# A change to a kernel

A Trainium2 kernel in raw Bass. Each change is traced through the code before it is run; then its result is given, and at the end why.

## The inputs

From the reference program:

~~~python
D_MODEL = 1024
BATCH = 1
SEQ = 2048
DEPTH = 2
CHUNK = 64
Q_BLOCK = 128
ROPE_THETA = 10000.0
EPS = 1e-6
DIFF_HEADS = 4
DIFF_HEAD_DIM = 64
DIFF_V_DIM = 2 * DIFF_HEAD_DIM
DIFF_QK = DIFF_HEADS * 2 * DIFF_HEAD_DIM
DIFF_WIDTH = DIFF_HEADS * DIFF_V_DIM
POOL_WINDOWS = (2, 4, 8, 16)
POOL_GROUPS = len(POOL_WINDOWS)
POOL_WIDTH = D_MODEL // 2
POOL_GROUP_DIM = POOL_WIDTH // POOL_GROUPS
AB_WIDTH = DIFF_WIDTH + POOL_WIDTH
AB_IN = 2 * DIFF_QK + DIFF_WIDTH + POOL_WIDTH + AB_WIDTH
SWA_HEADS = 16
SWA_KV_HEADS = 2
SWA_GROUP = SWA_HEADS // SWA_KV_HEADS
SWA_HEAD_DIM = 64
SWA_WIDTH = SWA_HEADS * SWA_HEAD_DIM
SWA_KV = SWA_KV_HEADS * SWA_HEAD_DIM
SWA_WINDOW = 128
WINDOW_CHUNKS = SWA_WINDOW // CHUNK
C_IN = SWA_WIDTH + 2 * SWA_KV + SWA_WIDTH
N_EVEN = (DEPTH + 1) // 2
N_ODD = DEPTH // 2
kernel_name = "hybrid_diffattn_pool_swa_sandwich"
_drawn_inputs = setup_inputs
def setup_inputs(seed: int = 0) -> dict:
    key = jax.random.key(seed)
    ks = jax.random.split(key, 12)
    f32 = jnp.float32
    nrm = lambda k, shape, s: jax.random.normal(k, shape, f32) * s
    return {
        "x": nrm(ks[0], (BATCH, SEQ, D_MODEL), 1.0),
        "norm_pre": 1.0 + nrm(ks[1], (DEPTH, D_MODEL), 0.05),
        "norm_post": 1.0 + nrm(ks[2], (DEPTH, D_MODEL), 0.05),
        "ab_w_in": nrm(ks[3], (N_EVEN, D_MODEL, AB_IN), D_MODEL ** -0.5),
        "ab_w_out": nrm(ks[4], (N_EVEN, AB_WIDTH, D_MODEL), AB_WIDTH ** -0.5),
        "diff_lambda": nrm(ks[5], (N_EVEN, 4, DIFF_HEAD_DIM), 0.1),
        "diff_subln": 1.0 + nrm(ks[6], (N_EVEN, DIFF_V_DIM), 0.05),
        "pool_w": nrm(ks[7], (N_EVEN, POOL_GROUPS, POOL_GROUP_DIM, POOL_GROUP_DIM), POOL_GROUP_DIM ** -0.5),
        "pool_scale": 1.0 + nrm(ks[8], (N_EVEN, POOL_WIDTH), 0.1),
        "c_w_in": nrm(ks[9], (N_ODD, D_MODEL, C_IN), D_MODEL ** -0.5),
        "c_w_out": nrm(ks[10], (N_ODD, SWA_WIDTH, D_MODEL), SWA_WIDTH ** -0.5),
        "c_sinks": nrm(ks[11], (N_ODD, SWA_HEADS), 0.5),
    }
def setup_inputs(seed=0):
    import zlib
    import numpy as np
    out = dict(_drawn_inputs(seed))
    spreads = {}
    factors = {'c_sinks': 8.0}
    for name, (base, spread) in spreads.items():
        noise = np.random.default_rng([zlib.crc32(name.encode()), seed]).standard_normal(out[name].shape)
        drawn = base * np.exp(spread * noise) if base else spread * noise
        out[name] = __import__('jax').numpy.asarray(drawn.astype(out[name].dtype))
    for name, factor in factors.items():
        out[name] = (out[name] * factor).astype(out[name].dtype)
    return out
~~~

## The kernel

This version passes the check below. Parts that the changes do not touch are left out, as marked.

~~~python
from contextlib import ExitStack
import numpy as np
import concourse.bass as bass
from concourse import mybir
F32 = mybir.dt.float32
F32R = mybir.dt.float32r
ALU = mybir.AluOpType
ACT = mybir.ActivationFunctionType
AX = mybir.AxisListType
P = 128
SEQ = 2048
DM = 1024
KT = DM // P
TT = SEQ // P
# ... lines 15 to 19 left out
HD = 64
# ... lines 21 to 55 left out
def phase_constants(nc, c, a):
    with ExitStack() as ctx:
# ... lines 58 to 91 left out
        def _(dve):
# ... lines 93 to 95 left out
            dve.tensor_tensor(lam_prod[:], lam_in[:, 0:4:2], lam_in[:, 1:4:2], ALU.mult).then_inc(step, 1)
            dve.wait_ge(step, 1)
            dve.reduce_sum(lam_sum[:], lam_prod[:], AX.X).then_inc(step, 1)
            dve.tensor_scalar(c.subln[:], subln_in[:], 1.0 - LAMBDA_INIT, None, ALU.mult)
# ... lines 100 to 108 left out
def norm_and_transpose(nc, c, src, gain, hn_hi, hn_lo):
    with ExitStack() as ctx:
        def sb(name, shape, dt=F32):
            return ctx.enter_context(nc.sbuf_tensor(name, shape, dt))
        def sem(name):
            return c.semaphore(nc, ctx, (name))
# ... lines 115 to 125 left out
        scaled = [sem(f"x_scaled{b}") for b in range(2)]
# ... lines 127 to 130 left out
        tiles = src.rearrange("(t p) d -> t p d", p=P)
# ... lines 132 to 136 left out
        def _(sp):
            sp.dma_start(g[:], bcast_row(gain, DM)).then_inc(g_loaded, 16)
            for b in range(2):
                sp.dma_start(x[b][:], tiles[b]).then_inc(x_loaded[b], 16)
            with sp.Fori(0, TT // 2 - 1) as i:
                for b in range(2):
                    sp.wait_ge(scaled[b], i + 1)
                    sp.dma_start(x[b][:], tiles[2 * i + 2 + b]).then_inc(x_loaded[b], 16)
        @block.scalar
        def _(act):
# ... lines 147 to 165 left out
            last = TT // 2 - 1
            stats(1, last, 4 * last + 2)
            evacuate(0, last, 2 * last)
            evacuate(1, last, 2 * last + 1)
        @block.vector
        def _(dve):
            def scale(b, i):
                dve.wait_ge(rstd_ready[b], i + 1)
                dve.wait_ge(turned[b], i + 1)
                dve.scalar_tensor_tensor(xs[b][:], x[b][:], rstd[b][:], g[:], ALU.mult, ALU.mult
                                         ).then_inc(scaled[b], 1)
# ... lines 177 to 184 left out
            dve.scalar_tensor_tensor(xs[0][:], x[0][:], rstd[0][:], g[:], ALU.mult, ALU.mult).then_inc(scaled[0], 1)
            dve.wait_ge(rstd_ready[1], 1)
            dve.scalar_tensor_tensor(xs[1][:], x[1][:], rstd[1][:], g[:], ALU.mult, ALU.mult).then_inc(scaled[1], 1)
            with dve.Fori(0, TT // 2 - 1) as i:
                for b in range(2):
                    evacuate(b, i, 2 * i + b)
                    dve.wait_ge(rstd_ready[b], i + 2)
                    dve.scalar_tensor_tensor(xs[b][:], x[b][:], rstd[b][:], g[:], ALU.mult, ALU.mult
                                             ).then_inc(scaled[b], 1)
            last = TT // 2 - 1
            for b in range(2):
                evacuate(b, last, 2 * last + b)
        @block.tensor
        def _(pe):
            def turn(b, i):
                pe.wait_ge(scaled[b], i + 1)
# ... lines 201 to 210 left out
def in_projection(nc, name, c, w, hn_hi, hn_lo, parts, out, load=None):
    groups = sum(2 * n for n, _, _ in parts)
    w_groups = w.rearrange("(k p) n -> p k n", p=P)
    with ExitStack() as ctx:
        def sb(nm, shape, dt=F32):
            return ctx.enter_context(nc.sbuf_tensor(f"{name}_{nm}", shape, dt))
        def sem(nm):
            return c.semaphore(nc, ctx, (f"{name}_{nm}"))
# ... lines 219 to 235 left out
        def walk(eng, step, first=0):
            done, ropes = 0, 0
            for at, (pairs, even, odd) in enumerate(parts):
                looped = pairs - 1 if at == len(parts) - 1 else pairs
                turned = [kind in ("query", "rope") for kind in (even, odd)]
                per = sum(turned)
                def pair(i, last):
                    for b, kind in enumerate((even, odd)):
                        m = done // 2 + i
                        r = ropes + per * i + (b if turned[0] else 0)
                        step(2 * m + b, m, b, r, kind, last)
# ... lines 247 to 256 left out
        def _(sp):
# ... lines 258 to 272 left out
            def step(n, m, b, r, kind, last):
                if not last:
# ... lines 275 to 286 left out
        def _(act):
# ... lines 288 to 296 left out
            def step(n, m, b, r, kind, last):
# ... lines 298 to 300 left out
                        act.wait_ge(stored[s], 16 * (n + 1))
                        act.activation(stage[s][:], c.bank[4 * b + s][:],
                                       ACT.Silu if kind == "silu" else ACT.Copy).then_inc(bank_free[b], 1)
                if not last:
                    act.wait_ge(product[b], 4 * m + 4)
                    split(m + 1, b)
            walk(act, step)
        @block.gpsimd
        def _(pool):
            pool.sem_inc(roped, 2)
            def split(m, b):
                pool.wait_ge(hi_ready[b], m + 1)
                pool.tensor_tensor(w_lo[b][:], w_raw[b][:], w_hi[b][:].bitcast(F32), ALU.subtract
                                   ).then_inc(lo_ready[b], 1)
            split(0, 0)
            split(0, 1)
            def step(n, m, b, r, kind, last):
                if kind in ("query", "rope"):
                    for s in range(NSB):
                        pool.wait_ge(bank_free[b], 4 * m + s + 5)
                        pool.wait_ge(stored[s], 16 * (n + 1))
                        pool.tensor_tensor(stage[s][:], direct[s % 2][:], rotated[s % 2][:], ALU.add
                                           ).then_inc(roped, 1)
                if not last:
                    split(m + 1, b)
            walk(pool, step)
        @block.vector
        def _(dve):
            dve.wait_ge(tables, 32)
            def step(n, m, b, r, kind, last):
                if kind not in ("query", "rope"):
                    return
                for s in range(NSB):
                    dve.wait_ge(product[b], 4 * m + s + 1)
                    dve.wait_ge(roped, 4 * r + s + 1)
                    bank = c.bank[4 * b + s]
                    tok = slice(s * SB, (s + 1) * SB)
                    factor = HD ** -0.5 if kind == "query" else 1.0
                    dve.scalar_tensor_tensor(direct[s % 2][:], bank[:], factor, cos[:, tok], ALU.mult, ALU.mult)
                    for src, dst in ((0, 32), (32, 0), (64, 96), (96, 64)):
                        rot = dve.scalar_tensor_tensor(rotated[s % 2][dst:dst + 32, :], bank[src:src + 32, :], factor,
                                                       sin[src:src + 32, tok], ALU.mult, ALU.mult)
                    rot.then_inc(bank_free[b], 1)
            walk(dve, step)
        @block.tensor
        def _(pe):
            def step(n, m, b, r, kind, last):
                pe.wait_ge(lo_ready[b], m + 1)
                for s in range(NSB):
                    pe.wait_ge(bank_free[b], 4 * m + s + 1)
                    tok = slice(s * SB, (s + 1) * SB)
                    for k in range(KT):
                        bank = c.bank[4 * b + s][:]
                        pe.matmul(bank, w_hi[b][:, k], hn_hi[:, k, tok], start=(k == 0), stop=False)
                        pe.matmul(bank, w_hi[b][:, k], hn_lo[:, k, tok], start=False, stop=False)
                        mm = pe.matmul(bank, w_lo[b][:, k], hn_hi[:, k, tok], start=False, stop=(k == KT - 1))
                    mm.then_inc(product[b], 1)
            if load is not None:
                for s in range(NSB):
                    pe.wait_ge(hn_loaded[s], 64)
            walk(pe, step)
def differential_attention(nc, c, proj, o_out):
    CH = 512
    STEPS = 2 * TT // 2
    UNITS = 2 * TT
    def chunks(u):
        keys = (u % TT + 1) * P
# ... lines 368 to 373 stand in the diff
    for u in range(UNITS + 2):
        if u % 2 == 1 and u // 2 + 1 < STEPS:
            turn_of["v", u // 2 + 1] = turns
            turns += 1
        if u >= 2:
            for n in range(len(chunks(u - 2))):
                turn_of[u - 2, n] = turns
                turns += 1
    with ExitStack() as ctx:
        def sb(name, shape, dt=F32):
            return ctx.enter_context(nc.sbuf_tensor("da_" + name, shape, dt))
        def sem(name):
            return c.semaphore(nc, ctx, ("da_" + name))
        raw_k = [sb(f"raw_k{r}", [P, 2, 2 * P]) for r in range(2)]
        raw_q = [sb(f"raw_q{r}", [P, 2, 2 * P]) for r in range(2)]
        raw_v = [sb(f"raw_v{r}", [P, 2 * P]) for r in range(2)]
        k_stack = [sb(f"k_stack{h}", [P, 2, SEQ], F32R) for h in range(2)]
        k_take = [sb(f"k_take{r}", [P, 2, 2 * P]) for r in range(2)]
        q_hi = [sb(f"q_hi{r}", [P, 2, 2 * P], F32R) for r in range(2)]
        q_lo = [sb(f"q_lo{r}", [P, 2, 2 * P], F32R) for r in range(2)]
        v_hi = [sb(f"v_hi{h}", [P, TT, P], F32R) for h in range(2)]
        v_lo = [sb(f"v_lo{h}", [P, TT, P], F32R) for h in range(2)]
        probs = [sb(f"probs{r}", [P, 2, SEQ]) for r in range(3)]
        wt_hi = [sb(f"wt_hi{r}", [P, TT, 2 * P], F32R) for r in range(2)]
        wt_lo = [sb(f"wt_lo{r}", [P, TT, 2 * P], F32R) for r in range(2)]
        o_stage = [sb(f"o_stage{r}", [P, 2 * P]) for r in range(2)]
        neg_max = [sb(f"neg_max{r}", [P, 2, 4]) for r in range(2)]
        sums = [sb(f"sums{r}", [P, 2, 4]) for r in range(2)]
        least = [sb(f"least{r}", [P, 2]) for r in range(2)]
        shift = [sb(f"shift{r}", [P, 2, 4]) for r in range(2)]
        factor = [sb(f"factor{r}", [P, 2, 4]) for r in range(2)]
        part = [sb(f"part{r}", [P, 2, 4]) for r in range(2)]
        total = [sb(f"total{r}", [P, 2]) for r in range(2)]
        inverse = [sb(f"inverse{r}", [P, 2]) for r in range(2)]
        weight = [sb(f"weight{r}", [P, 2, 4]) for r in range(2)]
        raw_loaded = [sem(f"raw_loaded{r}") for r in range(2)]
        split_hi = sem("split_hi")
        split_lo = sem("split_lo")
        scores = sem("scores")
        maxed = sem("maxed")
        exped = sem("exped")
        shifted = sem("shifted")
        factored = sem("factored")
# ... lines 417 to 422 stand in the diff
        turned_lo = sem("turned_lo")
        output = sem("output")
        staged = sem("staged")
        stored = [sem(f"stored{r}") for r in range(2)]
        sp_passed, pool_passed = sem("sp_passed"), sem("pool_passed")
        block = ctx.enter_context(nc.Block())
        s_bank, t_bank, o_bank = c.bank[0:4], c.bank[4:6], c.bank[6:8]
        LOADS = 80
        STATS = sum(3 if len(chunks(u)) > 1 else 1 for u in range(UNITS))
        stat_base = [sum(3 if len(chunks(v)) > 1 else 1 for v in range(u)) for u in range(UNITS + 1)]
        long_units = [u for u in range(UNITS) if len(chunks(u)) > 1]
        @block.sync
        def _(sp):
            for r in range(2):
                sp.sem_inc(stored[r], 16)
            with sp.Fori(0, 2) as i:
                def load(g):
                    h, j, r = g // 8, g % 8, g % 2
                    tok = slice(j * 2 * P, (j + 1) * 2 * P)
                    head = 2 * i + h
                    for half in range(2):
                        rows = slice(half * HD, (half + 1) * HD)
                        for dst, first in ((raw_k, G0["k"]), (raw_q, G0["q"])):
                            sp.dma_start(dst[r][rows], proj[first + head].rearrange("(m p) t -> p m t", m=2)[:, :, tok]
                                         ).then_inc(raw_loaded[r], 16)
                    sp.dma_start(raw_v[r][:], proj[G0["v"] + head, :, tok]).then_inc(raw_loaded[r], 16)
                def store(g):
                    h, j = g // 8, g % 8
                    sp.wait_ge(staged, STEPS * i + g + 1)
                    sp.sem_inc(sp_passed, 1)
                    sp.dma_start(o_out[2 * i + h, :, j * 2 * P:(j + 1) * 2 * P], o_stage[g % 2][:]
                                 ).then_inc(stored[g % 2], 16)
                load(0)
                load(1)
                for g in range(2, STEPS + 4):
                    if g < STEPS:
                        sp.wait_ge(split_lo, STEPS * i + g - 1)
                        sp.sem_inc(sp_passed, 1)
                        sp.wait_ge(turned, turns * i + turn_of["v", g - 2] + 1)
                        sp.sem_inc(sp_passed, 1)
                        load(g)
                    if g >= 4:
                        store(g - 4)
            for r in range(2):
                sp.wait_ge(stored[r], 16 * (STEPS + 1))
        @block.gpsimd
        def _(pool):
            with pool.Fori(0, 2) as i:
                def split(g):
                    h, j, r = g // 8, g % 8, g % 2
                    tok = slice(j * 2 * P, (j + 1) * 2 * P)
                    pool.wait_ge(split_hi, STEPS * i + g + 1)
                    pool.tensor_tensor(q_lo[r][:], raw_q[r][:], q_hi[r][:].bitcast(F32), ALU.subtract)
                    pool.tensor_tensor(k_stack[h][:, :, tok], raw_k[r][:], k_take[r][:], ALU.subtract
                                       ).then_inc(split_lo, 1)
                split(0)
                for u in range(UNITS + 1):
                    if u % 2 == 1 and u // 2 + 1 < STEPS:
                        split(u // 2 + 1)
                    if u >= 1:
                        v = u - 1
# ... lines 484 to 492 stand in the diff
            with act.Fori(0, 2) as i:
                def split(g):
                    h, j, r = g // 8, g % 8, g % 2
                    tok = slice(j * 2 * P, (j + 1) * 2 * P)
                    act.wait_ge(raw_loaded[r], LOADS * (STEPS // 2) * i + LOADS * (g // 2 + 1))
                    if g >= 2:
                        act.wait_ge(scores, 2 * CHUNKS * i + 2 * chunk_base[2 * g - 2])
                    act.activation(q_hi[r][:], raw_q[r][:], ACT.Copy)
                    act.activation(k_take[r][:].bitcast(F32R), raw_k[r][:], ACT.Copy, scale=c.lower[:]).then_inc(split_hi, 1)
                def values_hi(g):
                    t = turn_of["v", g]
                    act.wait_ge(turned, turns * i + t + 1)
                    act.activation(v_hi[g // 8][:, 2 * (g % 8):2 * (g % 8) + 2, :],
                                   t_bank[t % 2][:, 0:2 * P].rearrange("p (k n) -> p k n", n=P), ACT.Copy
                                   ).then_inc(turned_hi, 1)
                def factors(u):
                    if len(chunks(u)) > 1:
                        act.wait_ge(shifted, len(long_units) * i + long_units.index(u) + 1)
                        act.activation(factor[u % 2][:, :, 0:len(chunks(u))], shift[u % 2][:, :, 0:len(chunks(u))],
                                       ACT.Exp).then_inc(factored, 1)
                def exponentials(u, n):
                    at, keys = chunks(u)[n]
                    for m in range(2):
                        s = 2 * (chunk_base[u] + n) + m
                        if n == 0 and m == 0 and u >= 3:
                            last = len(chunks(u - 3)) - 1
                            act.wait_ge(turned, turns * i + turn_of[u - 3, last] + 1)
                        act.wait_ge(maxed, 2 * CHUNKS * i + s + 1)
                        act.activation(probs[u % 3][:, m, at:at + keys], s_bank[s % 4][:, 0:keys], ACT.Exp,
                                       bias=neg_max[u % 2][:, m, n:n + 1], accum_out=sums[u % 2][:, m, n:n + 1]
                                       ).then_inc(exped, 1)
                def weights_hi(u, n):
                    at, keys = chunks(u)[n]
                    t = turn_of[u, n]
                    if n == 0 and u % 2 == 0 and u >= 4:
                        act.wait_ge(output, STEPS * i + u // 2 - 1)
                    act.wait_ge(turned, turns * i + t + 1)
                    act.activation(wt_hi[u // 2 % 2][:, at // P:(at + keys) // P, (u % 2) * P:(u % 2 + 1) * P],
                                   t_bank[t % 2][:, 0:keys].rearrange("p (k n) -> p k n", n=P), ACT.Copy
                                   ).then_inc(turned_hi, 1)
                def take_output(g):
                    act.wait_ge(output, STEPS * i + g + 1)
                    act.wait_ge(stored[g % 2], 16 * (STEPS // 2) * i + 16 * (g // 2 + 1))
                    act.activation(o_stage[g % 2][:], o_bank[g % 2][:, 0:2 * P], ACT.Copy).then_inc(staged, 1)
                split(0)
                values_hi(0)
                for u in range(UNITS + 2):
# ... lines 540 to 554 stand in the diff
            with dve.Fori(0, 2) as i:
                def values_lo(g):
                    t = turn_of["v", g]
                    tiles = slice(2 * (g % 8), 2 * (g % 8) + 2)
                    dve.wait_ge(turned_hi, turns * i + t + 1)
                    dve.tensor_tensor(v_lo[g // 8][:, tiles, :], t_bank[t % 2][:, 0:2 * P].rearrange("p (k n) -> p k n", n=P),
                                      v_hi[g // 8][:, tiles, :].bitcast(F32), ALU.subtract).then_inc(turned_lo, 1)
                def chain(ins, u, n):
                    ins.then_inc(stat, 1)
                    dve.wait_ge(stat, STATS * i + stat_base[u] + n)
                def weights(u):
                    r, k = u % 2, len(chunks(u))
                    dve.wait_ge(exped, 2 * CHUNKS * i + 2 * chunk_base[u + 1])
                    if k > 1:
                        dve.wait_ge(factored, len(long_units) * i + long_units.index(u) + 1)
                        for m in range(2):
                            both = dve.tensor_tensor_reduce(out=part[r][:, m, 0:k], in0=factor[r][:, m, 0:k],
                                                            in1=sums[r][:, m, 0:k], scale=1.0, scalar=0.0, op0=ALU.mult,
                                                            op1=ALU.add, accum_out=total[r][:, m:m + 1])
                        both.then_inc(stat, 1)
                    yield
                    if k > 1:
                        dve.wait_ge(stat, STATS * i + stat_base[u] + 2)
                        dve.reciprocal(inverse[r][:], total[r][:]).then_inc(stat, 1)
                    else:
                        dve.reciprocal(inverse[r][:], sums[r][:, :, 0]).then_inc(stat, 1)
                    yield
                    dve.wait_ge(stat, STATS * i + stat_base[u] + (3 if k > 1 else 1))
                    if k > 1:
                        for m in range(2):
                            w = dve.tensor_scalar(weight[r][:, m, 0:k], factor[r][:, m, 0:k], inverse[r][:, m:m + 1],
                                                  c.lam[:, m:m + 1], ALU.mult, ALU.mult)
                    else:
                        w = dve.tensor_tensor(weight[r][:, :, 0], inverse[r][:], c.lam[:], ALU.mult)
                    w.then_inc(weighted, 1)
                    yield
                def maxima(u, n):
                    at, keys = chunks(u)[n]
                    for m in range(2):
                        s = 2 * (chunk_base[u] + n) + m
                        dve.wait_ge(scores, 2 * CHUNKS * i + s + 1)
                        dve.tensor_reduce(neg_max[u % 2][:, m, n:n + 1], s_bank[s % 4][:, 0:keys], AX.X, ALU.max,
                                          negate=True).then_inc(maxed, 1)
                def shifts(u):
                    r, k = u % 2, len(chunks(u))
                    if k > 1:
                        dve.wait_ge(maxed, 2 * CHUNKS * i + 2 * chunk_base[u + 1])
                        chain(dve.tensor_reduce(least[r][:], neg_max[r][:, :, 0:k], AX.X, ALU.min), u, 1)
                        dve.tensor_tensor(shift[r][:, :, 0:k], least[r][:].unsqueeze(2).to_broadcast([P, 2, k]),
# ... lines 604 to 612 stand in the diff
                def weights_lo(u, n):
                    at, keys = chunks(u)[n]
                    t = turn_of[u, n]
                    where = (slice(None), slice(at // P, (at + keys) // P), slice((u % 2) * P, (u % 2 + 1) * P))
                    dve.wait_ge(turned_hi, turns * i + t + 1)
                    dve.tensor_tensor(wt_lo[u // 2 % 2][where], t_bank[t % 2][:, 0:keys].rearrange("p (k n) -> p k n", n=P),
                                      wt_hi[u // 2 % 2][where].bitcast(F32), ALU.subtract).then_inc(turned_lo, 1)
                values_lo(0)
                for u in range(UNITS + 2):
# ... lines 622 to 628 stand in the diff
                    if u >= 2:
# ... lines 630 to 643 stand in the diff
                def turn_bank(t):
                    if t >= 2:
                        pe.wait_ge(turned_lo, turns * i + t - 1)
                def turn_values(g):
                    t = turn_of["v", g]
                    pe.wait_ge(raw_loaded[g % 2], LOADS * (STEPS // 2) * i + LOADS * (g // 2 + 1))
                    turn_bank(t)
                    for k in range(2):
                        tr = pe.transpose(t_bank[t % 2][:, k * P:(k + 1) * P], raw_v[g % 2][:, k * P:(k + 1) * P], c.ident[:])
                    tr.then_inc(turned, 1)
                def score(u, n):
                    h, g = u // TT, u // 2
                    at, keys = chunks(u)[n]
                    queries = slice((u % 2) * P, (u % 2 + 1) * P)
                    if n == 0 and u % 2 == 0:
                        pe.wait_ge(split_lo, STEPS * i + g + 1)
                    for m in range(2):
                        s = 2 * (chunk_base[u] + n) + m
                        if s >= 4:
                            pe.wait_ge(exped, 2 * CHUNKS * i + s - 3)
                        bank = s_bank[s % 4]
                        keys_moving = k_stack[h][:, m, at:at + keys]
                        pe.matmul(bank[:, 0:keys], q_hi[g % 2][:, m, queries], keys_moving, start=True, stop=False)
                        if at + keys == (u % TT + 1) * P:
                            pe.matmul(bank[:, keys - HD:keys], c.mask_q[:], c.mask_k[:], start=False, stop=False)
                        pe.matmul(bank[:, 0:keys], q_lo[g % 2][:, m, queries], keys_moving, start=False, stop=True
                                  ).then_inc(scores, 1)
# ... lines 671 to 696 stand in the diff
                        turn_values(u // 2 + 1)
                    for n in range(4):
                        if u >= 2 and n < len(chunks(u - 2)):
# ... lines 700 to 708 stand in the diff
    with ExitStack() as ctx:
        def sb(name, shape, dt=F32):
            return ctx.enter_context(nc.sbuf_tensor("pl_" + name, shape, dt))
        def sem(name):
            return c.semaphore(nc, ctx, ("pl_" + name))
        u = [sb(f"u{r}", [P, PAD + SEQ]) for r in range(2)]
        run = [sb(f"run{r}", [P, PAD + SEQ]) for r in range(2)]
        diff = [sb(f"diff{r}", [P, SEQ]) for r in range(2)]
        d_hi = [sb(f"d_hi{r}", [P, SEQ], F32R) for r in range(2)]
        d_lo = [sb(f"d_lo{r}", [P, SEQ], F32R) for r in range(2)]
        w_raw, w_hi, w_lo = sb("w_raw", [P, NGR, P]), sb("w_hi", [P, NGR, P], F32R), sb("w_lo", [P, NGR, P], F32R)
        edges = sb("edges", [P, NGR, 16])
        stage = [sb(f"stage{r}", [P, SB]) for r in range(4)]
        cleared, consts = sem("cleared"), sem("consts")
        u_loaded = [sem(f"u_loaded{r}") for r in range(2)]
        chained, differed = sem("chained"), sem("differed")
        hi_ready, lo_ready = sem("hi_ready"), sem("lo_ready")
        w_hi_ready, w_lo_ready = sem("w_hi_ready"), sem("w_lo_ready")
        product, staged = sem("product"), sem("staged")
        stored = [sem(f"stored{r}") for r in range(4)]
        block = ctx.enter_context(nc.Block())
        @block.sync
        def _(sp):
            sp.dma_start(w_raw[:], w.rearrange("g c d -> c g d")).then_inc(consts, 16)
            sp.dma_start(edges[:], edge).then_inc(consts, 16)
            for g in range(NGR):
                if g >= 2:
                    sp.wait_ge(differed, g - 1)
                sp.dma_start(u[g % 2][:, PAD:], proj[G0["u"] + g]).then_inc(u_loaded[g % 2], 16)
            for g in range(NGR):
                for s in range(NSB):
                    sp.wait_ge(staged, NSB * g + s + 1)
                    sp.dma_start(b_out[g, :, s * SB:(s + 1) * SB], stage[s][:]).then_inc(stored[s], 16)
            for s in range(NSB):
                sp.wait_ge(stored[s], 16 * NGR)
        @block.gpsimd
        def _(pool):
            for r in range(2):
                pool.memset(u[r][:, 0:PAD], 0.0)
                pool.memset(run[r][:, 0:PAD], 0.0).then_inc(cleared, 1)
            pool.wait_ge(w_hi_ready, 1)
            pool.tensor_tensor(w_lo[:], w_raw[:], w_hi[:].bitcast(F32), ALU.subtract).then_inc(w_lo_ready, 1)
            for g in range(NGR):
                pool.wait_ge(hi_ready, g + 1)
                pool.tensor_tensor(d_lo[g % 2][:], diff[g % 2][:], d_hi[g % 2][:].bitcast(F32), ALU.subtract
                                   ).then_inc(lo_ready, 1)
        @block.vector
        def _(dve):
            steps = 0
            def chain(ins):
                nonlocal steps
                steps += 1
                ins.then_inc(chained, 1)
                dve.wait_ge(chained, steps)
            dve.wait_ge(cleared, 2)
            dve.wait_ge(consts, 32)
            for g, win in enumerate(WINDOWS):
                token = u[g % 2]
                dve.wait_ge(u_loaded[g % 2], 16 * (g // 2 + 1))
                src, span = token, 1
                for r in range(win.bit_length() - 1):
                    dst = run[r % 2]
                    chain(dve.tensor_tensor(dst[:, PAD:], src[:, PAD:], src[:, PAD - span:PAD + SEQ - span], ALU.add))
                    src, span = dst, 2 * span
                if g >= 2:
                    dve.wait_ge(lo_ready, g - 1)
                chain(dve.scalar_tensor_tensor(diff[g % 2][:], src[:, PAD:], 1.0 / win, token[:, PAD:],
                                               ALU.mult, ALU.subtract))
                chain(dve.tensor_tensor(diff[g % 2][:, 0:16], src[:, PAD:PAD + 16], edges[:, g, :], ALU.mult))
# ... lines 778 to 780 left out
        def _(act):
            act.wait_ge(consts, 32)
            act.activation(w_hi[:], w_raw[:], ACT.Copy).then_inc(w_hi_ready, 1)
            def take(g):
                for s in range(NSB):
# ... lines 786 to 788 left out
                    act.activation(stage[s][:], c.bank[4 * (g % 2) + s][:], ACT.Copy, scale=c.pool_scale[:, g:g + 1]
                                   ).then_inc(staged, 1)
# ... lines 791 to 799 left out
        def _(pe):
            pe.wait_ge(w_lo_ready, 1)
            for g in range(NGR):
                pe.wait_ge(lo_ready, g + 1)
                for s in range(NSB):
                    if g >= 2:
                        pe.wait_ge(staged, NSB * (g - 2) + s + 1)
# ... lines 807 to 812 left out
def output_projection(nc, c, name, w, y_in, x_in, gain_post, h_out, heads=None, gain_pre=None, hn_out=None):
# ... lines 814 to 817 left out
    with ExitStack() as ctx:
        def sb(nm, shape, dt=F32):
            return ctx.enter_context(nc.sbuf_tensor(f"{name}_{nm}", shape, dt))
        def sem(nm):
            return c.semaphore(nc, ctx, (f"{name}_{nm}"))
# ... lines 823 to 939 left out
        def _(pool):
# ... lines 941 to 943 left out
            def b_side(s, p, loads):
                if heads:
                    pool.wait_ge(y_loaded[p], Y_LOADS * loads)
                    pool.tensor_tensor(y[p][:, b_rows], y[p][:, b_rows], gate[p][:, b_rows], ALU.mult
                                       ).then_inc(b_gated, 1)
            def o_side(s, p):
                if heads:
                    pool.wait_ge(normed, s + 1)
                    pool.tensor_tensor(y[p][:, o_rows], y[p][:, o_rows], gate[p][:, o_rows], ALU.mult
# ... lines 953 to 956 left out
            def residual(t, q, loads):
                pool.wait_ge(x_loaded[q], 16 * loads)
                pool.wait_ge(post_done, t + 1)
                pool.tensor_tensor(h[q][:], h[q][:], x[q][:], ALU.add).then_inc(h_ready, 1)
# ... lines 961 to 1048 left out
        def _(dve):
            dve.wait_ge(gains_loaded, 32 if hn_out is not None else 16)
            def subln(s, p):
                if heads:
                    dve.wait_ge(rms_ready, s + 1)
                    dve.scalar_tensor_tensor(flat(y[p][:, o_rows]), flat(y[p][:, o_rows]), c.subln[:], flat(rms[:]),
                                             ALU.mult, ALU.mult).then_inc(normed, 1)
# ... lines 1056 to 1059 left out
            def post(t, q, stores):
                dve.wait_ge(sums, 2 * t + 2)
                dve.tensor_tensor(ss[q][:, 2:3], ss[q][:, 0:1], ss[q][:, 1:2], ALU.add).then_inc(sum_ready, 1)
                dve.wait_ge(h_stored[q], 16 * stores)
                dve.wait_ge(post_ready, t + 1)
                for m in range(2):
                    cols = slice(m * SB, (m + 1) * SB)
                    z = dve.scalar_tensor_tensor(h[q][:, cols], y_bank[2 * q + m][:], rstd[q][:, 0:1], g_post[:, cols],
                                                 ALU.mult, ALU.mult)
                z.then_inc(post_done, 1)
            def pre(t, q):
                if hn_out is not None:
                    dve.wait_ge(pre_ready, t + 1)
                    dve.scalar_tensor_tensor(xs[:], h[q][:], rstd[q][:, 1:2], g_pre[:], ALU.mult, ALU.mult
# ... lines 1074 to 1102 left out
        def _(pe):
# ... lines 1104 to 1111 left out
            def multiply(t, p, q, m):
                bank = y_bank[2 * q + m][:]
                tok, cols = slice(q * P, (q + 1) * P), slice(m * SB, (m + 1) * SB)
                for k in range(KT):
                    pe.matmul(bank, y_hi[p][:, k, tok], w_hi[:, k, cols], start=(k == 0), stop=False)
                    pe.matmul(bank, y_hi[p][:, k, tok], w_lo[:, k, cols], start=False, stop=False)
                    mm = pe.matmul(bank, y_lo[p][:, k, tok], w_hi[:, k, cols], start=False, stop=(k == KT - 1))
                if m == 1:
                    mm.then_inc(product, 1)
# ... lines 1121 to 1147 left out
def sliding_window_attention(nc, c, proj, y_out):
    BT = 256
    BLOCKS = SEQ // BT
    PER = 8
    BATCHES = BLOCKS * PER
    UN = 4
# ... lines 1154 to 1156 left out
    with ExitStack() as ctx:
        def sb(name, shape, dt=F32):
            return ctx.enter_context(nc.sbuf_tensor("sw_" + name, shape, dt))
        def sem(name):
            return c.semaphore(nc, ctx, ("sw_" + name))
# ... lines 1162 to 1172 left out
        probs = [sb(f"probs{r}", [P, UN, P]) for r in range(4)]
# ... lines 1174 to 1189 left out
        totalled, inverted, weighted = sem("totalled"), sem("inverted"), sem("weighted")
        turned, turned_hi, turned_lo = sem("turned"), sem("turned_hi"), sem("turned_lo")
# ... lines 1192 to 1201 left out
        def passes(eng, slot, drain=None):
            def run(i, first, last):
                for p in range(2):
                    for j in range(PER):
                        def lacks(back=0, ahead=0):
                            return (first and PER * p + j < back) or (last and p + ahead > 1)
# ... lines 1208 to 1214 left out
        def before(p, j, n):
            at = PER * p + j - n
            return (at // PER) % 2, at % PER
        @block.sync
        def _(sp):
            for p in range(2):
                sp.sem_inc(stored[p], 16)
            def load(B, p, first=False):
                skip = HD if first else 0
                tok = bass.ds(B * BT, BT)
                window = slice(0, BT) if first else bass.ds(B * BT - HD, KEEP)
# ... lines 1226 to 1239 left out
            load(0, 0, first=True)
# ... lines 1241 to 1259 left out
        def _(pool):
# ... lines 1261 to 1271 left out
            def normalize(b, r):
                pool.wait_ge(inverted, b + 1)
                pool.tensor_tensor(probs[r][:], probs[r][:], inverse[r][:].unsqueeze(2).to_broadcast([P, UN, P]),
                                   ALU.mult).then_inc(weighted, 1)
# ... lines 1276 to 1288 left out
        def _(act):
# ... lines 1290 to 1299 left out
            def exponentials(b, p, j):
                r = j % 4
                act.wait_ge(floored, b + 1)
                for u in range(UN):
                    act.activation(probs[r][:, u], s_bank[r][:, u * P:(u + 1) * P], ACT.Exp, bias=neg_max[r][:, u:u + 1],
# ... lines 1305 to 1331 left out
        def _(dve):
            for half in range(2):
                rows = slice(half * HD, (half + 1) * HD)
                dve.tensor_copy(sink[rows], c.sinks[rows].rearrange("p (k u m) -> p k u m", k=2, m=2)[:, :, :, half])
                dve.tensor_scalar(neg_sink[rows], c.sinks[rows].rearrange("p (k u m) -> p k u m", k=2, m=2)[:, :, :, half],
                                  -1.0, None, ALU.mult).then_inc(sinks_ready, 1)
# ... lines 1338 to 1345 left out
            def maxima(b, j):
# ... lines 1347 to 1353 left out
                dve.tensor_tensor(shift[r][:], sink[:, kv], neg_max[r][:], ALU.add).then_inc(floored, 1)
            def inverses(b, r):
                dve.wait_ge(exped, b + 1)
                dve.tensor_tensor(total[r][:], sums[r][:], sink_exp[r][:], ALU.add).then_inc(totalled, 1)
                dve.wait_ge(totalled, b + 1)
                dve.reciprocal(inverse[r][:], total[r][:]).then_inc(inverted, 1)
            def weights_lo(b, r):
                dve.wait_ge(turned_hi, b + 1)
                dve.tensor_tensor(wt_lo[r][:], t_bank[r][:], wt_hi[r][:].bitcast(F32), ALU.subtract).then_inc(turned_lo, 1)
            def take(b, p, j, B_loads, stores):
# ... lines 1364 to 1368 left out
                for half in range(2):
                    rows = slice(half * HD, (half + 1) * HD)
                    groups = slice(UN * kv, UN * kv + UN)
                    last = dve.tensor_tensor(y[p][rows, groups, tok],
                                             o_bank[rows].rearrange("p (u m q) -> p u m q", u=UN, m=2)[:, :, half],
                                             gate[p][rows, groups, tok], ALU.mult)
                last.then_inc(gated, 1)
# ... lines 1376 to 1396 left out
        def _(pe):
# ... lines 1398 to 1405 left out
            def score(b, p, j, B, first, lacks):
# ... lines 1407 to 1412 left out
                keys = k_stack[p][:, kv, n * HD:n * HD + P]
                for u in range(UN):
                    bank = s_bank[r][:, u * P:(u + 1) * P]
                    heads = slice(8 * kv + 2 * u, 8 * kv + 2 * u + 2)
                    pe.matmul(bank, q_hi[p][:, n, heads], keys, start=True, stop=False)
                    if first:
                        pe.matmul(bank[:, 0:HD], c.mask_all[:], c.mask_k[:], start=False, stop=False)
                    mm = pe.matmul(bank, q_lo[p][:, n, heads], keys, start=False, stop=True)
                mm.then_inc(scores, 1)
            def turn_weights(b, j, lacks):
                if not lacks(back=4):
                    pe.wait_ge(turned_lo, b - 1)
                pe.wait_ge(weighted, b + 1)
                for u in range(UN):
                    tr = pe.transpose(t_bank[j % 2][:, u * P:(u + 1) * P], probs[j % 4][:, u], c.ident[:])
                tr.then_inc(turned, 1)
            def values(b, p, j, lacks):
                n, kv, r = j // 2, j % 2, j % 2
                if not lacks(back=4):
                    pe.wait_ge(gated, b)
                pe.wait_ge(turned_lo, b + 1)
                pe.matmul(o_bank[:], v_hi[p][:, n, kv], wt_hi[r][:], start=True, stop=False)
                pe.matmul(o_bank[:], v_hi[p][:, n, kv], wt_lo[r][:], start=False, stop=False)
                pe.matmul(o_bank[:], v_lo[p][:, n, kv], wt_hi[r][:], start=False, stop=True).then_inc(product, 1)
            pe.wait_ge(cleared, 2)
            turn_values(0, 0, 1)
            def slot(i, p, j, b, lacks):
# ... lines 1440 to 1447 left out
                if not lacks(back=3):
                    pb, jb = before(p, j, 3)
                    values(b - 3, pb, jb, lacks)
            def drain():
                none = lambda back=0, ahead=0: False
                turn_weights(BATCHES - 2, 6, none)
                values(BATCHES - 3, 1, 5, none)
                turn_weights(BATCHES - 1, 7, none)
                values(BATCHES - 2, 1, 6, none)
                values(BATCHES - 1, 1, 7, none)
            passes(pe, slot, drain)
def build(nc, a, out):
# ... lines 1460 to 1468 left out
    with ExitStack() as ctx:
        def sb(name, shape, dt=F32):
            return ctx.enter_context(nc.sbuf_tensor(name, shape, dt))
        c.bank = [ctx.enter_context(nc.psum_tensor(f"bank{i}", [P, SB], F32)) for i in range(8)]
# ... lines 1473 to 1477 left out
        with ExitStack() as layer:
            hn_hi = layer.enter_context(nc.sbuf_tensor("hn0_hi", [P, KT, SEQ], F32R))
# ... lines 1480 to 1487 left out
        with ExitStack() as layer:
            hn_hi = layer.enter_context(nc.sbuf_tensor("hn1_hi", [P, KT, SEQ], F32R))
# ... lines 1490 to 1509 left out
~~~

## The check

Each version is built for the chip and then run in the instruction-level simulator with its race detector on. The run must end, and the outputs must be finite and agree with the reference within bounds. A version can fail by a data race, a semaphore race, a deadlock, NaN or inf, wrong values, a read of memory that it has not written, or a refusal by the build. The simulator fills memory that was never written with NaN and refuses most reads of bytes that still belong to an earlier tile.

## Change 1, to the kernel above

~~~diff
--- before.py
+++ after.py
@@ -368,6 +368,8 @@
         return [(at, min(CH, keys - at)) for at in range(0, keys, CH)]
     chunk_base = [sum(len(chunks(v)) for v in range(u)) for u in range(UNITS + 1)]
     CHUNKS = chunk_base[UNITS]
+    every = [(u, n) for u in range(UNITS) for n in range(len(chunks(u)))]
+    by_pool, by_vector = every[0::2], every[1::2]
     turn_of, turns = {}, 0
     turn_of["v", 0] = turns
     turns += 1
@@ -417,6 +419,8 @@
         stat = sem("stat")
         weighted = sem("weighted")
         second = sem("second")
+        both_scaled = sem("both_scaled")
+        pool_joined = sem("pool_joined")
         joined = sem("joined")
         turned = sem("turned")
         turned_hi = sem("turned_hi")
@@ -484,9 +488,16 @@
                         pool.wait_ge(weighted, UNITS * i + v + 1)
                         pool.sem_inc(pool_passed, 1)
                         for n, (at, keys) in enumerate(chunks(v)):
-                            span = probs[v % 3][:, 1, at:at + keys]
-                            pool.tensor_scalar(span, span, weight[v % 2][:, 1, n:n + 1], 1.0, ALU.mult, ALU.mult
-                                               ).then_inc(second, 1)
+                            first, other = probs[v % 3][:, 0, at:at + keys], probs[v % 3][:, 1, at:at + keys]
+                            scaled = pool.tensor_scalar(other, other, weight[v % 2][:, 1, n:n + 1], 1.0, ALU.mult, ALU.mult)
+                            if (v, n) in by_vector:
+                                scaled.then_inc(second, 1)
+                            else:
+                                pool.tensor_scalar(first, first, weight[v % 2][:, 0, n:n + 1], 1.0, ALU.mult, ALU.mult
+                                                   ).then_inc(both_scaled, 1)
+                                k = by_pool.index((v, n))
+                                pool.wait_ge(both_scaled, len(by_pool) * i + k + 1)
+                                pool.tensor_tensor(first, first, other, ALU.add).then_inc(pool_joined, 1)
         @block.scalar
         def _(act):
             act.preload_act_table_set("natural_log_exp_and_others")
@@ -540,15 +551,16 @@
                     if u % 2 == 1 and u // 2 + 1 < STEPS:
                         split(u // 2 + 1)
                         values_hi(u // 2 + 1)
-                    if 1 <= u <= UNITS:
-                        factors(u - 1)
                     for n in range(4):
                         if u >= 2 and n < len(chunks(u - 2)):
                             weights_hi(u - 2, n)
+                        if 1 <= u <= UNITS and n == 0:
+                            factors(u - 1)
                         if u < UNITS and n < len(chunks(u)):
                             exponentials(u, n)
-                    if u % 2 == 1 and u >= 5:
-                        take_output((u - 5) // 2)
+                        if u % 2 == 0 and u >= 6 and n == 0:
+                            take_output((u - 6) // 2)
+                take_output(STEPS - 2)
                 take_output(STEPS - 1)
         @block.vector
         def _(dve):
@@ -604,9 +616,8 @@
                                           neg_max[r][:, :, 0:k], ALU.subtract).then_inc(shifted, 1)
                 def join(u, n):
                     at, keys = chunks(u)[n]
-                    if n == 0:
-                        dve.wait_ge(weighted, UNITS * i + u + 1)
-                    dve.wait_ge(second, CHUNKS * i + chunk_base[u] + n + 1)
+                    k = by_vector.index((u, n))
+                    dve.wait_ge(second, len(by_vector) * i + k + 1)
                     first, other = probs[u % 3][:, 0, at:at + keys], probs[u % 3][:, 1, at:at + keys]
                     dve.scalar_tensor_tensor(first, first, weight[u % 2][:, 0, n:n + 1], other, ALU.mult, ALU.add
                                              ).then_inc(joined, 1)
@@ -622,7 +633,6 @@
                     if u % 2 == 1 and u // 2 + 1 < STEPS:
                         values_lo(u // 2 + 1)
                     steps = weights(u - 1) if 1 <= u <= UNITS else iter(())
-                    next(steps, None)
                     if u < UNITS:
                         maxima(u, 0)
                     next(steps, None)
@@ -630,14 +640,18 @@
                         weights_lo(u - 2, 0)
                     next(steps, None)
                     for n in range(4):
+                        if n == 1:
+                            next(steps, None)
                         if n > 0 and u < UNITS and n < len(chunks(u)):
                             maxima(u, n)
                         if n > 0 and u >= 2 and n < len(chunks(u - 2)):
                             weights_lo(u - 2, n)
-                        if 1 <= u <= UNITS and n < len(chunks(u - 1)):
-                            join(u - 1, n)
+                        if n > 0 and (u - 1, n - 1) in by_vector:
+                            join(u - 1, n - 1)
                     if u < UNITS:
                         shifts(u)
+                    if (u - 1, 3) in by_vector:
+                        join(u - 1, 3)
         @block.tensor
         def _(pe):
             with pe.Fori(0, 2) as i:
@@ -671,26 +685,31 @@
                 def turn_weights(u, n):
                     at, keys = chunks(u)[n]
                     t = turn_of[u, n]
-                    pe.wait_ge(joined, CHUNKS * i + chunk_base[u] + n + 1)
+                    if (u, n) in by_vector:
+                        pe.wait_ge(joined, len(by_vector) * i + by_vector.index((u, n)) + 1)
+                    else:
+                        pe.wait_ge(pool_joined, len(by_pool) * i + by_pool.index((u, n)) + 1)
                     turn_bank(t)
                     for k in range(keys // P):
                         tr = pe.transpose(t_bank[t % 2][:, k * P:(k + 1) * P],
                                           probs[u % 3][:, 0, at + k * P:at + (k + 1) * P], c.ident[:])
                     tr.then_inc(turned, 1)
-                def values(g):
+                def values(g, part, parts):
                     h, j, r = g // 8, g % 8, g % 2
-                    if g >= 2:
-                        pe.wait_ge(staged, STEPS * i + g - 1)
-                    last = turn_of[2 * g + 1, len(chunks(2 * g + 1)) - 1]
-                    pe.wait_ge(turned_lo, turns * i + last + 1)
+                    if part == 0:
+                        if g >= 2:
+                            pe.wait_ge(staged, STEPS * i + g - 1)
+                        last = turn_of[2 * g + 1, len(chunks(2 * g + 1)) - 1]
+                        pe.wait_ge(turned_lo, turns * i + last + 1)
                     tiles = 2 * j + 2
-                    for k in range(tiles):
+                    for k in range(part * tiles // parts, (part + 1) * tiles // parts):
                         q = slice(P if k == tiles - 1 else 0, 2 * P)
                         out = o_bank[r][:, q]
                         pe.matmul(out, v_hi[h][:, k], wt_hi[r][:, k, q], start=(k == 0), stop=False)
                         pe.matmul(out, v_hi[h][:, k], wt_lo[r][:, k, q], start=False, stop=False)
                         mm = pe.matmul(out, v_lo[h][:, k], wt_hi[r][:, k, q], start=False, stop=(k == tiles - 1))
-                    mm.then_inc(output, 1)
+                    if part == parts - 1:
+                        mm.then_inc(output, 1)
                 turn_values(0)
                 for u in range(UNITS + 2):
                     if u % 2 == 1 and u // 2 + 1 < STEPS:
@@ -700,9 +719,9 @@
                             turn_weights(u - 2, n)
                         if u < UNITS and n < len(chunks(u)):
                             score(u, n)
-                    if u % 2 == 0 and u >= 4:
-                        values((u - 4) // 2)
-                values(STEPS - 1)
+                        if u >= 4:
+                            values((u - 4) // 2, 4 * (u % 2) + n, 8)
+                values(STEPS - 1, 0, 1)
 def pooling(nc, c, proj, w, edge, b_out):
     PAD = 16
     NGR = len(WINDOWS)
~~~

### Trace

1. The hunks in order.
 - Lists: `every` names all (u, n); `by_pool = every[0::2]`, `by_vector = every[1::2]`.
 - Semaphores `both_scaled` and `pool_joined` are added.
 - Pool: scales `probs[v % 3][:, 1]`. Vector chunks increment `second`; pool chunks also scale map 0, wait on `both_scaled`, add, and increment `pool_joined`.
 - Scalar: `factors(u - 1)` moves after `weights_hi(u - 2, 0)`; `take_output` moves to even u >= 6, with two calls after the loop.
 - Vector `join`: the `weighted` wait goes and `second` is counted over `by_vector`.
 - Vector loop: the three `next` calls move later; joins lag one n, and chunk 3 follows `shifts`.
 - PE: `turn_weights` picks its semaphore; `values` is cut into eight parts over two iterations, using `o_bank`.

2. Counts. A head has 4*1+4*2+4*3+4*4 = 40 chunks, so `every` has 80 and each list 40. Indices: (0,0) is 0, pool; (1,0) is 1, vector; (4,0) is 4, pool; (4,1) is 5, vector. `second` and `joined` both rise by 40 per trip of `Fori`, matching `len(by_vector) * i + k + 1`. `both_scaled` and `pool_joined` also rise by 40. Each has one incrementing engine, so no different increment can satisfy a wait.

3. Pool neighbours. For a pool chunk, `scaled` carries no increment; only the map 0 scale does. Can the add read `other` early? Each Q7 core takes instructions in order from its queue, so the completion of the map 0 scale covers the earlier scale of `other` as well. The Trainium skill's GPSIMD page limits the stale-read hazard to partitions a different core wrote. The add waits for `both_scaled`, which completes the later of the two scales and with it the earlier. The existing split likewise signs `q_lo` and `k_stack` with the second instruction's increment. All operands are SBUF, legal for Pool.

4. Removed `weighted` wait in `join`. Vector reads `weight[u % 2][:, 0, n]`, which it wrote itself. Pool waited `weighted >= UNITS * i + v + 1` before the scale that increments `second`, and join waits on `second`. The chain weight, `weighted`, Pool, `second`, join survives. `exped` was awaited before the weight, so map 0 is also final.

5. Does a pool chunk leave `weight` open to overwrite? Vector writes `weight[v % 2]` for v+2 in iteration v+3. In iteration v+2 it runs `weights_lo(v, n)` for every n, waiting `turned_hi`, which follows `turned`, which follows `pool_joined` or `joined`. Pool's reads for v are therefore over. `probs[v % 3]` is reused after the last `turned` of v, and PE turns chunks in order after each join. Both close.

6. Generator placement, u = 5: `values_lo`, `maxima(5,0)`, step 1 of `weights(4)`, `weights_lo(3,0)`, step 2, then at n = 1 step 3 and `weighted`. Then `maxima(5,1)` and `join(4,0)` if listed; (4,0) is pool, so none. At n = 2, `join(4,1)`. `shifts(5)` comes last, so `stat` is `stat_base[5]` before its chain increments to +1. For u = 0, (-1, n) is in no list. At u = 32 `weights(31)` completes; `(31,3)` has index 79, vector, and joins after the loop. Every vector chunk is joined once, in list order.

7. `neg_max`, `sums`, `shift`, `factor`. `maxima(u,0)` now precedes `weights(u-1)` step 1; it writes slot u%2, last read by unit u-2, whose `exped` and, for more than one chunk, `factored` (which follows the `shifted` of `shifts(u-2)`) were awaited in iteration u-1. `exponentials(u)` overwrites `sums[u%2]` only after `maxed` for u, later than `weights(u-2)`. `factors(u-1)` waits `shifted`, issued after `weights(u-3)` read that factor slot. `shifts(u)` follows Vector's `factored` wait for u-2. No overlap remains.

8. Cycle at n = 0? Vector iteration u step 1 waits `factored` for u-1; Scalar reaches it after `weights_hi(u-2,0)`. That needs PE's turn of (u-2,0), whose join is in Vector iteration u-1 or in Pool's unit u-2. The turn bank needs `turned_lo` of t-2: at even u a chunk of u-3, and at odd u the last chunk of u-3, handled in Vector iteration u-1. So step 1 is reached. Chunk 3: `join(u-2,3)` ends Vector iteration u-1, before PE's iteration u turn requires it. Pool's split at odd u waits only for Scalar's start of iteration u, which needs Pool units up to u-3. No cycle.

9. `values` parts. g = 0, tiles = 2: parts 0-2 empty, part 3 takes k = 0, parts 4-6 empty, part 7 takes k = 1. g = 7, tiles = 16: two k each. Part 7 starts at 7*tiles//8 < tiles, so `mm` exists for the increment. Parts run 0-3 at u = 2g+4 and 4-7 at 2g+5. The last loop trip u = 33 ends g = 14; `values(15, 0, 1)` follows. Only o_bank[r] holds the open group; transposes and scores use other banks, so no `first_mm` clears its bits.

10. Later `output`. Part 0 at u = 2g+4 waits `staged` for g-2, taken in Scalar iteration 2g+2, and `turned_lo` for unit 2g+1, finished in Vector iteration 2g+3. Does Scalar's `weights_hi(2g,0)` at iteration 2g+2 wait for a later PE point? It needs values(g-2), ended in PE iteration 2g+1. `take_output(g)` at 2g+6 needs PE 2g+5. Both are earlier. `wt_hi`/`wt_lo` slots are rewritten only after that output. Outputs: u = 6..32 gives g 0..13, then 14 and 15: sixteen.

11. SP: load(g) follows store(g-5), needing take_output(g-5) in Scalar iteration 2g-4; its users start at iteration 2g-1. Example g = 8: iteration 12 against 15. Clear.

12. Second trip of `Fori`. PE's values(15) waited all `turned_lo`, freeing `t_bank` and the score banks. Scalar's next split follows `take_output(15)`, freeing `wt_hi`, `v_hi` and `q_hi`. `values(0)` in `o_bank[0]` follows new `turned_lo` increments, which follow Scalar's `take_output(14)`. Ordered.

13. Arithmetic: other*w1, first*w0 and their sum equal the old join apart from rounding. The body of `c.semaphore` is left out; two more names show nothing against it.

14. Nothing found fails. The riskiest new access is Pool's in-place update of map 0 and its reads of `weight`, closed by `pool_joined`, through `turned` and `turned_hi`, in `weights_lo` before Vector's rewrite. The forecast is a pass.

Verdict before the run: it passes the check (chance of passing: 88 in 100).

### Result

The version passed the check.

## Why change 1 passed

A near version deadlocked:

~~~text
DeadlockException: Deadlock detected!
simulate(): machine quiescent with 7 timeline(s) still parked — deadlock:
  Core 0: PL waits for DVE, DVE waits for PL.
  The program has branches, so an instruction said to be still to come may never run.
  Core 0: PL is stuck at I-2953 (EventSemaphore, just before kernel.py:492): da_weighted (Sem148) is 1 and must be >= 2. DVE I-4821 (TensorTensor, kernel.py:600) adds 1 on each pass of its loop, and DVE is stuck in that loop at I-4841; 31 more instructions would add to it.
[cut]
~~~

From that version to this one:

~~~diff
--- before.py
+++ after.py
@@ -647,8 +647,10 @@
                         if n > 0 and u >= 2 and n < len(chunks(u - 2)):
                             weights_lo(u - 2, n)
-                        if (u - 1, n) in by_vector:
-                            join(u - 1, n)
+                        if n > 0 and (u - 1, n - 1) in by_vector:
+                            join(u - 1, n - 1)
                     if u < UNITS:
                         shifts(u)
+                    if (u - 1, 3) in by_vector:
+                        join(u - 1, 3)
         @block.tensor
         def _(pe):
~~~

The easiest place to break is the order of `weighted` and `second` between Vector and Pool. Pool waits `weighted >= UNITS * i + v + 1` before scaling unit v. `join` waits for `second`, which that scaling increments. Vector must therefore issue the third stage of `weights(u - 1)`, which increments `weighted`, before any join of that unit. The diff moves that stage to `if n == 1: next(steps, None)`.

The near version called `join(u - 1, n)` already at n = 0. Unit 0's only chunk has index 0 and belongs to Pool, so u = 1 was harmless. Unit 1's chunk has index 1 and belongs to Vector. At u = 2, n = 0, Vector waited for `second` from Pool's unit 1, while Pool waited for `weighted` to reach 2. The message shows exactly this: `da_weighted` is 1 and must be >= 2, PL waits for DVE, DVE waits for PL. The 31 increments still to come are units 1 to 31. The line for DVE's own stuck instruction is cut from the message, but `join` holds the only wait in this Vector block on a semaphore that Pool increments.

In this version `if n > 0 and (u - 1, n - 1) in by_vector` puts `join(1, 0)` at n = 1, after the third `next`. The join of chunk 3 after `shifts(u)` keeps the delayed chunk from being lost. The rule comes from the code's in-order waits and from the message. A chip run is not run.

The trace in hindsight. The forecast was right. Steps 4 and 6 supply the order that decides it: the `weighted` to `second` chain, and stage 3 ahead of the joins. Neither asks about a join at n = 0, and step 14 names another access as the riskiest.

Step 8, "at even u a chunk of u-3": at u = 4 the chunk (2,0) has t = 5, and t - 2 = 3 is the values turn of g = 2. Its "at odd u the last chunk of u-3" fails at u = 31 and 33, which have no values turn: there t - 2 is the last chunk but one, (28,2) at u = 31. Each of these turns is handled in Vector iteration u-1 or earlier, so the conclusion holds.

Step 8, "needs Pool units up to u-3": at u = 15 Scalar has needed `exponentials(14, 3)`, so `maxima(14, 3)`, which follows `join(13, 1)`, index 29. That needs Pool's unit 13, which is u-2. Pool runs it before the split, so no cycle forms.

The pass settles the doubt about `c.semaphore`, whose lines are left out, for build and simulator.

To carry over. When a producing step is moved later inside an unrolled engine loop, check for the first unit that uses the other engine's reply that the increment the other engine needs is still issued before the wait for that reply.
